# Final normalisation after the last layer rebuilt on per-token statistics, trailing loads and gain work dropped, and the SSD off-diagonal step split in two

A Trainium2 kernel in raw Bass, reviewed for correctness before it was run.

## The reference

~~~python
import math
import jax, jax.numpy as jnp
from jax import lax
import numpy as np
D_MODEL = 1024
BATCH = 1
SEQ = 256
DEPTH = 2
DEC_BATCH = 1
DEC_SEQ = 512
PAST_LEN = 128
N_MEM = 256
HY_WIDTH = 512
HY_CONV = 3
HY_EMB = 33
HY_BANDS = (HY_EMB - 1) // 2
HY_ORDER = 64
HY_DECAY_TARGET = 1e-2
HY_FAST_PCT = 0.3
HY_SLOW_PCT = 1.5
SSM_WIDTH = 512
SSM_HEAD_DIM = 64
SSM_HEADS = SSM_WIDTH // SSM_HEAD_DIM
SSM_GROUPS = 2
SSM_STATE = 128
SSM_CONV = 5
SSM_CHUNK = 128
BC_WIDTH = SSM_GROUPS * SSM_STATE
XBC_WIDTH = SSM_WIDTH + 2 * BC_WIDTH
MIX_WIDTH = HY_WIDTH + SSM_WIDTH
IN_WIDTH = 3 * HY_WIDTH + SSM_WIDTH + XBC_WIDTH + 2 * SSM_HEADS
XA_HEADS = 4
XA_HEAD_DIM = D_MODEL // XA_HEADS
D_FF = 4 * D_MODEL
EPS = 1e-5
kernel_name = "hyena_ssd_parallel_encoder"
f32 = jnp.float32
def rmsnorm(x, w):
    xf = x.astype(f32)
    y = xf * lax.rsqrt(jnp.mean(xf * xf, axis=-1, keepdims=True) + EPS) * w.astype(f32)
    return y.astype(x.dtype)
def centred_dwconv(x, w, b):
    K = w.shape[0]
    pad = K // 2
    L = x.shape[1]
    xp = jnp.pad(x, ((0, 0), (pad, pad), (0, 0)))
    return sum(xp[:, k:k + L] * w[k] for k in range(K)) + b
def hyena_filters(L, fw1, fb1, fw2, fb2, fw3, fb3, freq):
    t = jnp.linspace(0.0, 1.0, L, dtype=f32)[:, None]
    w = (2.0 * math.pi / L) * jnp.arange(L, dtype=f32)[:, None]
    f = jnp.linspace(1e-4, HY_BANDS - 1, HY_BANDS, dtype=f32)[None, :]
    feats = jnp.concatenate([t, jnp.cos(f * w), -jnp.sin(f * w)], axis=-1)
    fr = freq.astype(f32)
    h = jnp.sin(fr * (feats @ fw1.astype(f32) + fb1.astype(f32)))
    h = jnp.sin(fr * (h @ fw2.astype(f32) + fb2.astype(f32)))
    h = (h @ fw3.astype(f32) + fb3.astype(f32)).reshape(L, 2, HY_WIDTH)
    max_decay = math.log(HY_DECAY_TARGET) / HY_FAST_PCT
    min_decay = math.log(HY_DECAY_TARGET) / HY_SLOW_PCT
    deltas = jnp.abs(jnp.linspace(min_decay, max_decay, HY_WIDTH, dtype=f32))
    h = h * jnp.exp(-t * deltas)[:, None, :]
    return h[:, 0], h[:, 1]
def bidir_long_conv(u, h_fwd, h_bwd):
    L = u.shape[1]
    k = jnp.concatenate([h_fwd, jnp.zeros((1, h_fwd.shape[1]), f32), h_bwd[:0:-1]], axis=0)
    kf = jnp.fft.rfft(k, n=2 * L, axis=0)
    uf = jnp.fft.rfft(u.astype(f32), n=2 * L, axis=1)
    return jnp.fft.irfft(uf * kf[None], n=2 * L, axis=1)[:, :L]
def segsum_exp(a):
    q = a.shape[-1]
    cs = jnp.cumsum(a, axis=-1)
    diff = cs[..., :, None] - cs[..., None, :]
    mask = jnp.tril(jnp.ones((q, q), dtype=bool))
    return jnp.where(mask, jnp.exp(jnp.where(mask, diff, 0.0)), 0.0)
def ssd_scan(x, dt, A, B, C):
    b, l, h, p = x.shape
    g, n = B.shape[2], B.shape[3]
    r = h // g
    q = SSM_CHUNK
    c = l // q
    xd = (x.astype(f32) * dt[..., None]).reshape(b, c, q, g, r, p)
    dA = (dt * A.astype(f32)).reshape(b, c, q, g, r).transpose(0, 3, 4, 1, 2)
    Bc = B.astype(f32).reshape(b, c, q, g, n)
    Cc = C.astype(f32).reshape(b, c, q, g, n)
    a_cs = jnp.cumsum(dA, axis=-1)
    Lmat = segsum_exp(dA)
    cb = jnp.einsum("bclgn,bcsgn->bgcls", Cc, Bc)
    y_diag = jnp.einsum("bgrcls,bcsgrp->bclgrp", cb[:, :, None] * Lmat, xd)
    decay_states = jnp.exp(a_cs[..., -1:] - a_cs)
    states = jnp.einsum("bcsgn,bgrcs,bcsgrp->bcgrpn", Bc, decay_states, xd)
    chunk_decay = jnp.exp(a_cs[..., -1])
    def step(hstate, inp):
        s, d = inp
        return hstate * d[..., None, None] + s, hstate
    h0 = jnp.zeros((b, g, r, p, n), f32)
    _, prev = lax.scan(step, h0, (jnp.moveaxis(states, 1, 0), jnp.moveaxis(chunk_decay, -1, 0)))
    prev = jnp.moveaxis(prev, 0, 1)
    y_off = jnp.einsum("bclgn,bcgrpn,bgrcl->bclgrp", Cc, prev, jnp.exp(a_cs))
    return (y_diag + y_off).reshape(b, l, h, p)
def hybrid_mixer(u, p, i):
    b, L, _ = u.shape
    proj = u @ p["w_in"][i]
    o1 = 3 * HY_WIDTH
    o2 = o1 + SSM_WIDTH
    o3 = o2 + XBC_WIDTH
    hy = centred_dwconv(proj[..., :o1], p["hy_conv_w"][i], p["hy_conv_b"][i])
    x0, x1, v = jnp.split(hy, 3, axis=-1)
    h_fwd, h_bwd = hyena_filters(L, p["hy_fw1"][i], p["hy_fb1"][i], p["hy_fw2"][i], p["hy_fb2"][i],
                                 p["hy_fw3"][i], p["hy_fb3"][i], p["hy_sin_freq"][i])
    z = (v * x1).astype(f32)
    z = bidir_long_conv(z, h_fwd, h_bwd) + z * p["hy_bias"][i].astype(f32)
    y_hy = rmsnorm(x0.astype(f32) * z, p["hy_norm"][i])
    gate = proj[..., o1:o2]
    xbc = jax.nn.silu(centred_dwconv(proj[..., o2:o3], p["ssm_conv_w"][i], p["ssm_conv_b"][i]))
    xs = xbc[..., :SSM_WIDTH].reshape(b, L, SSM_HEADS, SSM_HEAD_DIM)
    Bm = xbc[..., SSM_WIDTH:SSM_WIDTH + BC_WIDTH].reshape(b, L, SSM_GROUPS, SSM_STATE)
    Cm = xbc[..., SSM_WIDTH + BC_WIDTH:].reshape(b, L, SSM_GROUPS, SSM_STATE)
    dt = jax.nn.softplus(proj[..., o3:].astype(f32).reshape(b, L, 2, SSM_HEADS)
                         + p["ssm_dt_bias"][i].astype(f32))
    A = -jnp.exp(p["ssm_A_log"][i].astype(f32))
    y_f = ssd_scan(xs, dt[:, :, 0], A[0], Bm, Cm)
    y_b = ssd_scan(xs[:, ::-1], dt[:, ::-1, 1], A[1], Bm[:, ::-1], Cm[:, ::-1])[:, ::-1]
    y_ssm = y_f + y_b + xs.astype(f32) * p["ssm_D"][i].astype(f32)[:, None]
    y_ssm = rmsnorm(y_ssm.reshape(b, L, SSM_WIDTH) * jax.nn.silu(gate.astype(f32)), p["ssm_norm"][i])
    y = jnp.concatenate([y_hy, y_ssm], axis=-1).astype(u.dtype)
    return y @ p["w_out"][i]
def memory_cross_attention(u, mem_n, w_q, w_kv, w_o):
    b, L, _ = u.shape
    m = mem_n.shape[1]
    q = (u @ w_q).reshape(b, L, XA_HEADS, XA_HEAD_DIM)
    kv = (mem_n @ w_kv).reshape(b, m, 2, XA_HEADS, XA_HEAD_DIM)
    k, v = kv[:, :, 0], kv[:, :, 1]
    s = jnp.einsum("bqhd,bkhd->bhqk", q.astype(f32), k.astype(f32)) * (XA_HEAD_DIM ** -0.5)
    a = jax.nn.softmax(s, axis=-1)
    o = jnp.einsum("bhqk,bkhd->bqhd", a, v.astype(f32)).reshape(b, L, D_MODEL).astype(u.dtype)
    return o @ w_o
def trunk(x, mem, p):
    for i in range(DEPTH):
        x = x + hybrid_mixer(rmsnorm(x, p["norm_mix"][i]), p, i).astype(x.dtype)
        x = x + memory_cross_attention(rmsnorm(x, p["norm_xattn"][i]), rmsnorm(mem, p["norm_mem"][i]),
                                       p["w_q"][i], p["w_kv"][i], p["w_o"][i]).astype(x.dtype)
        hdn = rmsnorm(x, p["norm_mlp"][i]) @ p["w_up"][i]
        x = x + (jnp.square(jax.nn.relu(hdn)) @ p["w_down"][i]).astype(x.dtype)
    return rmsnorm(x, p["norm_final"])
def setup_inputs(seed: int = 0) -> dict:
    key = jax.random.key(seed)
    ks = iter(jax.random.split(key, 40))
    def nrm(shape, scale):
        return scale * jax.random.normal(next(ks), shape, f32)
    def gain(shape):
        return 1.0 + nrm(shape, 0.02)
    dt0 = jnp.exp(jax.random.uniform(next(ks), (DEPTH, 2, SSM_HEADS), f32, math.log(1e-3), math.log(1e-1)))
    dt_bias = dt0 + jnp.log(-jnp.expm1(-dt0))
    a_log = jnp.log(jax.random.uniform(next(ks), (DEPTH, 2, SSM_HEADS), f32, 1.0, 16.0))
    return {
        "x_prompt": nrm((BATCH, SEQ, D_MODEL), 1.0),
        "x_sample": nrm((DEC_BATCH, DEC_SEQ, D_MODEL), 1.0),
        "mem_prompt": nrm((BATCH, N_MEM, D_MODEL), 1.0),
        "mem_sample": nrm((DEC_BATCH, N_MEM, D_MODEL), 1.0),
        "norm_mix": gain((DEPTH, D_MODEL)),
        "w_in": nrm((DEPTH, D_MODEL, IN_WIDTH), D_MODEL ** -0.5),
        "hy_conv_w": nrm((DEPTH, HY_CONV, 3 * HY_WIDTH), HY_CONV ** -0.5),
        "hy_conv_b": nrm((DEPTH, 3 * HY_WIDTH), 0.02),
        "hy_fw1": nrm((DEPTH, HY_EMB, HY_ORDER), HY_EMB ** -0.5),
        "hy_fb1": nrm((DEPTH, HY_ORDER), 0.02),
        "hy_fw2": nrm((DEPTH, HY_ORDER, HY_ORDER), HY_ORDER ** -0.5),
        "hy_fb2": nrm((DEPTH, HY_ORDER), 0.02),
        "hy_fw3": nrm((DEPTH, HY_ORDER, 2 * HY_WIDTH), HY_ORDER ** -0.5),
        "hy_fb3": nrm((DEPTH, 2 * HY_WIDTH), 0.02),
        "hy_sin_freq": gain((DEPTH, HY_ORDER)),
        "hy_bias": nrm((DEPTH, HY_WIDTH), 0.1),
        "hy_norm": gain((DEPTH, HY_WIDTH)),
        "ssm_conv_w": nrm((DEPTH, SSM_CONV, XBC_WIDTH), SSM_CONV ** -0.5),
        "ssm_conv_b": nrm((DEPTH, XBC_WIDTH), 0.02),
        "ssm_dt_bias": dt_bias,
        "ssm_A_log": a_log,
        "ssm_D": gain((DEPTH, SSM_HEADS)),
        "ssm_norm": gain((DEPTH, SSM_WIDTH)),
        "w_out": nrm((DEPTH, MIX_WIDTH, D_MODEL), MIX_WIDTH ** -0.5),
        "norm_xattn": gain((DEPTH, D_MODEL)),
        "norm_mem": gain((DEPTH, D_MODEL)),
        "w_q": nrm((DEPTH, D_MODEL, D_MODEL), D_MODEL ** -0.5),
        "w_kv": nrm((DEPTH, D_MODEL, 2 * D_MODEL), D_MODEL ** -0.5),
        "w_o": nrm((DEPTH, D_MODEL, D_MODEL), D_MODEL ** -0.5),
        "norm_mlp": gain((DEPTH, D_MODEL)),
        "w_up": nrm((DEPTH, D_MODEL, D_FF), D_MODEL ** -0.5),
        "w_down": nrm((DEPTH, D_FF, D_MODEL), D_FF ** -0.5),
        "norm_final": gain((D_MODEL,)),
    }
def reference(x_prompt, x_sample, mem_prompt, mem_sample, norm_mix, w_in, hy_conv_w, hy_conv_b,
              hy_fw1, hy_fb1, hy_fw2, hy_fb2, hy_fw3, hy_fb3, hy_sin_freq, hy_bias, hy_norm,
              ssm_conv_w, ssm_conv_b, ssm_dt_bias, ssm_A_log, ssm_D, ssm_norm, w_out,
              norm_xattn, norm_mem, w_q, w_kv, w_o, norm_mlp, w_up, w_down, norm_final):
    p = dict(norm_mix=norm_mix, w_in=w_in, hy_conv_w=hy_conv_w, hy_conv_b=hy_conv_b,
             hy_fw1=hy_fw1, hy_fb1=hy_fb1, hy_fw2=hy_fw2, hy_fb2=hy_fb2, hy_fw3=hy_fw3, hy_fb3=hy_fb3,
             hy_sin_freq=hy_sin_freq, hy_bias=hy_bias, hy_norm=hy_norm,
             ssm_conv_w=ssm_conv_w, ssm_conv_b=ssm_conv_b, ssm_dt_bias=ssm_dt_bias, ssm_A_log=ssm_A_log,
             ssm_D=ssm_D, ssm_norm=ssm_norm, w_out=w_out,
             norm_xattn=norm_xattn, norm_mem=norm_mem, w_q=w_q, w_kv=w_kv, w_o=w_o,
             norm_mlp=norm_mlp, w_up=w_up, w_down=w_down, norm_final=norm_final)
    y_prompt = trunk(x_prompt, mem_prompt, p)
    y_sample = trunk(x_sample, mem_sample, p)
    return (y_prompt, y_sample)
_drawn_inputs = setup_inputs
def setup_inputs(seed=0):
    import zlib
    import numpy as np
    out = dict(_drawn_inputs(seed))
    spreads = {}
    factors = {'hy_sin_freq': 3.323,
     'hy_norm': 3.898,
     'ssm_D': 8.0,
     'ssm_norm': 3.972,
     'norm_xattn': 8.0,
     'norm_mem': 8.0,
     'norm_mlp': 2.688,
     'norm_final': 2.743}
    for name, (base, spread) in spreads.items():
        noise = np.random.default_rng([zlib.crc32(name.encode()), seed]).standard_normal(out[name].shape)
        drawn = base * np.exp(spread * noise) if base else spread * noise
        out[name] = __import__('jax').numpy.asarray(drawn.astype(out[name].dtype))
    for name, factor in factors.items():
        out[name] = (out[name] * factor).astype(out[name].dtype)
    return out
~~~

## The kernel before

This version passed the check below.

Parts that the change does not touch are left out, as marked.

~~~python
from contextlib import ExitStack
import numpy as np
import concourse.bass as bass
from concourse import mybir
F32 = mybir.dt.float32
F32R = mybir.dt.float32r
ALU = mybir.AluOpType
ACT = mybir.ActivationFunctionType
AX = mybir.AxisListType
P = 128
DEPTH = 2
D = 1024
KT = D // P
LP, LS = 256, 512
T = LP + LS
TT = T // P
NMEM = 256
M2 = 2 * NMEM
HY = 512
SSM = 512
HEADS = 8
GROUPS = 2
XH = 4
XD = D // XH
QUARTERS = 4
EPS = 1e-5
NEG = -1e30
SEQS = ((0, 2), (2, 6))
SEGS = ((0, LP), (LP, T))
C_IN, C_GATE, C_OUT, C_V0, C_K, C_V1, C_Q, C_O, C_MLP = 0, 20, 24, 32, 36, 44, 48, 56, 64
STREAM = C_MLP + 16 * QUARTERS
FAST = QUARTERS - 1
CH = STREAM - 8 * FAST
LOADS = CH // 2 + 2 * FAST
AHEAD = 2
T_IN, T_OUT, T_K, T_Q, T_O, T_MLP = 0, 20, 28, 36, 44, 52
TILES = T_MLP + 64 - 8 * FAST
HALF_T = T // 2
N_FEAT, N_WIN, N_FWD, N_INV = 0, 1, 4, 10
DFT = N_INV + 3
_off = 0
PAR = {}
# ... lines 43 to 48 left out
NPAR = _off
CONST = {n: i * P for i, n in enumerate(("ident", "upper", "lower", "maskf", "maskb", "ones"))}
# ... lines 51 to 56 left out
NCONST = CONST["eps"] + 1
TWO_PI = 2 * np.pi
PI_PARTS = []
# ... lines 60 to 65 left out
ROUND = 1.5 * 2 ** 23
# ... lines 67 to 73 left out
def build_trunk(nc, xT, memT, wstream, dft, fw3, params, consts, yT):
    ctx = ExitStack()
    with ctx:
        def sem(name):
            return ctx.enter_context(nc.semaphore(name))
        BASE = 16512
        TB = 4 * KT * T
# ... lines 81 to 94 left out
        X = place("X", [P, KT, T], oX)
# ... lines 96 to 198 left out
        G = [ctx.enter_context(nc.psum_tensor(f"G{i}", [P, 1024], F32)) for i in range(2)]
        M = [ctx.enter_context(nc.psum_tensor(f"M{i}", [P, 1024], F32)) for i in range(2)]
        PS, OUT_BANKS = (G[0], G[1], M[0]), (0, 1, 2, 1, 0, 1, 0, 1)
        MB = [M[0][:, 0:512], M[0][:, 512:1024], M[1][:, 0:512], M[1][:, 512:1024]]
        GB = [G[0][:, 0:512], G[0][:, 512:1024], G[1][:, 0:512], G[1][:, 512:1024]]
# ... lines 204 to 266 left out
        NORMS = 5
# ... lines 268 to 273 left out
        STEPS = ((0, 2, 3), (1, 5, 4), (0, 3, 4), (1, 4, 3), (0, 4, 5), (1, 3, 2), (0, 0, 1), (1, 1, 0))
        STARTS = (0, 1, 6, 7)
        NS = len(STEPS)
        TILE_ORDER = (0, 1, 4, 5, 2, 3)
        Z_TILES = (((3, 5), (2, 4)), ((3, 5), (2, 4)), ((0,), (1,)), ((1,), (0,)), ((2,), (5,)), ((4,), (3,)))
        K_BANKS, S_BANK, O_BANK = ((MB[0], MB[1]), (MB[2], MB[3])), MB[0], MB[1]
        Z_BANKS = ((GB[0], GB[1]), (GB[2], GB[3]))
        INV_SAMPLE = MB
        INV_PROMPT = [GB[j // 2][:, (j % 2) * 256:(j % 2) * 256 + 256] for j in range(4)]
        Y_BANKS = (GB[0], GB[1])
        B_BANKS = (MB[0], MB[1], MB[0])
# ... lines 285 to 290 left out
        def _(sp):
            g0 = CONST["g_first"]
            sp.dma_start(raw[:, 0, :], wstream[0]).then_inc(raw_in[0], 16)
            sp.dma_start(cst[:, g0:g0 + KT], consts[:, g0:g0 + KT]).then_inc(s_gain, 16)
            for k in range(KT):
                sp.dma_start(X[:, k, :], xT[k * P:(k + 1) * P, :]).then_inc(x_in[k], 16)
            sp.dma_start(raw[:, 1, :], wstream[1]).then_inc(raw_in[1], 16)
            sp.dma_start(cst[:, 0:g0], consts[:, 0:g0]).then_inc(s_cst, 16)
            sp.dma_start(cst[:, g0 + KT:], consts[:, g0 + KT:]).then_inc(s_cst, 16)
            sp.dma_start(par[:, :], params[0]).then_inc(s_par, 16)
            sp.wait_ge(lo_first, 4)
            def chunks(L, first, number):
                with sp.Fori(0, number // AHEAD) as i:
                    for s in range(AHEAD):
                        c = i * AHEAD + (first + s)
                        sp.wait_ge(hi_done, c * 2 + (L * CH * 2 + 2))
                        sp.dma_start(raw[:, s, :], wstream[c + (L * STREAM + AHEAD)]).then_inc(raw_in[s], 16)
            for L in range(DEPTH):
                sp.dma_start(ring[0:33, 0, 0:T], dft[N_FEAT][0:33, 0:T]).then_inc(ring_in[0], 16)
                chunks(L, 0, C_GATE + 2)
                sp.wait_ge(psum_free, L * TILES + 20 + 2)
                sp.dma_start(fw3_fwd, fw3[L][0:66, 0:HY]).then_inc(fw3_in, 16)
                sp.dma_start(fw3_bwd, fw3[L][0:66, HY:D]).then_inc(fw3_in, 16)
                sp.dma_start(acc[64:66, 0:T], dft[N_FEAT][64:66, 0:T]).then_inc(fw3_in, 16)
                for k in range(2):
                    c, w = L * CH + C_GATE + 2 + k, L * STREAM + C_GATE + 2 + k
# ... lines 317 to 320 left out
                    sp.wait_ge(hi_done, c * 2 + 2)
                    sp.dma_start(raw[:, k, :], wstream[w + AHEAD]).then_inc(raw_in[k], 16)
                for n in range(N_FWD, N_INV):
                    u = n - 2
# ... lines 325 to 335 left out
                for k in range(KT):
                    c = L * CH + C_OUT + k
                    sp.wait_ge(hi_done, c * 2 + 2)
                    sp.dma_start(raw[:, k % AHEAD, :], wstream[L * STREAM + C_OUT + k + AHEAD]).then_inc(raw_in[k % AHEAD], 16)
                    if k < 2:
                        sp.wait_ge(fw_mm, L * 6 + 6)
# ... lines 342 to 344 left out
                chunks(L, C_V0, C_MLP + 16 - C_V0)
                for q in range(1, QUARTERS):
                    U, w = (L * FAST + q - 1) * 4, L * STREAM + C_MLP + 16 * q
                    def pair(p, buf, arrived):
                        for row in range(2):
                            if p > 1:
                                sp.wait_ge(u_dlo, 4 * (U + p - 2) + 4)
                                sp.wait_ge(u_hi, 7 * (U + p - 2) + (6, 7)[row])
                            sp.dma_start(buf[:, row, :], wstream[w + 2 * p + row]).then_inc(arrived[row], 16)
                    if q == 1:
                        sp.wait_ge(c_lo, 28 * (L + 1))
                    else:
                        sp.wait_ge(u_dlo, 4 * U)
                        sp.wait_ge(u_hi, 7 * U)
                    pair(1, raw_b, raw_b_in)
                    pair(2, raw, raw_in)
                    pair(3, raw_b, raw_b_in)
                    pair(4, raw, raw_in)
                    for m in range(8):
                        c = L * CH + C_MLP + 8 + 8 * q + m
                        sp.wait_ge(hi_done, c * 2 + 2)
                        sp.dma_start(raw[:, m % 2, :], wstream[w + 8 + m + AHEAD]).then_inc(raw_in[m % 2], 16)
                sp.wait_ge(xg_mix, L * KT + 2 * KT)
                sp.dma_start(par[:, :], params[L + 1]).then_inc(s_par, 16)
            for k in range(KT):
                sp.wait_ge(out_r, k + 1)
                sp.dma_start(yT[k * P:(k + 1) * P, :], outs[:, k, :]).then_inc(out_done, 16)
            sp.wait_ge(out_done, KT * 16)
        @block.gpsimd
        def _(pool):
            def low_halves(L, c):
                for h in range(2):
                    part = slice(h * 512, (h + 1) * 512)
                    pool.wait_ge(neg_done, 2 * (L * CH + c - AHEAD) + h + 1)
                    low = wxl[:, part] if c == C_OUT + 2 else wlo[:, c % 2, part]
                    pool.dma_start(low, wstream[stream(L, c)][:, part],
                                   accum_op=ALU.add).then_inc(lo_in[c % 2][h], 16)
            for L in range(DEPTH):
                for c in range(0 if L else AHEAD, C_MLP + 16):
                    low_halves(L, c)
                for q in range(1, QUARTERS):
                    U, w = (L * FAST + q - 1) * 4, L * STREAM + C_MLP + 16 * q
# ... lines 387 to 397 left out
        def _(act):
            def split(s, c, halves=(0, 1)):
                for h in halves:
                    part = slice(h * 512, (h + 1) * 512)
                    act.wait_ge((half_used, chunk_used)[h], c + 1)
                    act.activation(wlo[:, s, part], raw[:, s, part], ACT.Copy, scale=-1.0).then_inc(neg_done, 1)
                    act.activation(whi[:, s, part], raw[:, s, part], ACT.Copy).then_inc(hi_done, 1)
            def high_part(L, c, halves=(0, 1)):
                s = (c + 2) % AHEAD
                act.wait_ge(raw_in[s], 16 * (L * LOADS + (c + 2) // AHEAD + 1))
                split(s, L * CH + c, halves)
            def gained(m, ready, dst_hi, gain, sq_n, square_first=False):
                act.wait_ge(*ready)
                if not square_first:
                    act.activation(dst_hi[:, m, :], X[:, m, :], ACT.Copy, scale=gain).then_inc(g_hi, 1)
                act.wait_ge(acc_step, sq_n + 1)
                act.activation(sq[:, 0:T], X[:, m, :], ACT.Square).then_inc(sq_done, 1)
                if square_first:
                    act.activation(dst_hi[:, m, :], X[:, m, :], ACT.Copy, scale=gain).then_inc(g_hi, 1)
            def std(value, cols=TT, load=False):
                if load:
                    act.preload_act_table(ACT.Sqrt)
                act.wait_ge(st_var, value)
                act.activation(stat[:, 1, 0:cols], stat[:, 0, 0:cols], ACT.Sqrt).then_inc(st_std, 1)
            def first_chunk(s):
                act.wait_ge(raw_in[s], 16)
                for h in range(2):
                    part = slice(h * 512, (h + 1) * 512)
# ... lines 426 to 428 left out
            for m in range(KT):
                act.wait_ge(x_in[m], 16)
                act.activation(A_hi[:, m, :], X[:, m, :], ACT.Copy, scale=c_("g_first", m, m + 1)).then_inc(g_hi, 1)
            first_chunk(1)
            for m in range(KT):
                act.activation(x_sq[:, m, :], X[:, m, :], ACT.Square).then_inc(pre_sq, 1)
            for L in range(DEPTH):
                act.wait_ge(s_par, L * 16 + 16)
                act.activation(wdt2[:, :, 0, :], par_("wdt", 0, 128).rearrange("p (k c) -> p k c", k=KT),
                               ACT.Copy).then_inc(wdt_h, 1)
                act.activation(negA[:, :], par_("alog", 0, 16), ACT.Exp).then_inc(wdt_h, 1)
                for j in range(20):
                    high_part(L, C_IN + j)
# ... lines 442 to 634 left out
                def first_up():
                    for m in range(8):
                        high_part(L, C_MLP + m)
                        if m == 0:
                            std(L * NORMS + 5, TT, True)
                        act.wait_ge(psum_free, L * TILES + T_MLP + m + 3)
                        act.activation(hidf[m % 2][:, :], relu[m % 2][:, :], ACT.Square).then_inc(h_sq, 1)
                        act.wait_ge(h_sq, L * 8 + (m + 1))
                        act.activation(B_hi[:, m, :], hidf[m % 2][:, :], ACT.Copy).then_inc(h_hi, 1)
# ... lines 644 to 653 left out
                def pair_neg(q, p, i):
                    arrived, k = arrival(q, p)
                    row, col = ((0, 0), (0, 1), (1, 1))[i]
                    act.wait_ge(arrived[row], 16 * (k + 1))
                    act.activation(w_low[i][:, :], quad(p, row, col), ACT.Copy, scale=-1.0).then_inc(u_neg[i], 1)
                def weight_high(q, j):
                    U, (p, n) = (L * FAST + q - 1) * 4, divmod(j, 7)
# ... lines 661 to 669 left out
                def fast_up(q):
                    U0 = (L * FAST + q - 1) * 4
                    for i in range(28):
# ... lines 673 to 677 left out
                        else:
                            s, part = part_of(i)
                            if i % 2 == 0:
                                act.wait_ge(raw_in[s], 16 * (L * LOADS + (C_MLP + 16) // 2 + 6 * (q - 1) + 2 + 1))
                            act.activation(wlo[:, s, part], raw[:, s, part], ACT.Copy, scale=-1.0).then_inc(neg_done, 1)
                            act.activation(whi[:, s, part], raw[:, s, part], ACT.Copy).then_inc(hi_done, 1)
                        if n in (0, 5, 6) and i < 21:
# ... lines 685 to 688 left out
                        if n == 1:
                            act.activation(p_five, bank[1][:, 0:HALF_T], ACT.Copy).then_inc(u_p5, 1)
                        if n == 4:
                            act.activation(h_buf[1], bank[0][:, 0:HALF_T], ACT.Relu).then_inc(u_c11, 1)
                            act.wait_ge(u_c11, U + 1)
                            act.activation(h_buf[1], h_buf[1], ACT.Square).then_inc(u_sq, 1)
                            act.wait_ge(u_sq, U + 1)
                        if n >= 3:
                            k, half, buf, ready = ((1, 1, 0, 1), (0, 0, 1, None), (0, 1, 0, 2), (1, 0, 1, 3))[n - 3]
                            if ready is not None:
                                act.wait_ge(u_h, 3 * U + ready)
                            act.activation(B_hi[:, 2 * (i // 7) + k, half * HALF_T:(half + 1) * HALF_T], h_buf[buf],
                                           ACT.Copy).then_inc(u_hh, 1)
                def mlp_down(q):
                    c = L * CH + C_MLP + 8 + 8 * q
                    for m in range(8):
                        s = m % 2
                        last = q == QUARTERS - 1
                        if q == 0 and m < 4:
                            combine(m)
                        if last and m == 7:
                            gained(m, (psum_free, L * TILES + (TILES - 8 + m + 3)), A_hi, par_("g_next", m), L * 24 + (16 + m), True)
                        if m < 6 or last:
                            first = (C_MLP + 8) // 2 if q == 0 else (C_MLP + 16) // 2 + 6 * (q - 1) + 2
                            act.wait_ge(raw_in[s], 16 * (L * LOADS + first + (m + 2) // 2 + 1))
                            split(s, c + m)
                        else:
                            for i in ((0, 1), (2,))[m - 6]:
                                pair_neg(q + 1, 0, i)
                            for h in range(2):
                                act.wait_ge((half_used, chunk_used)[h], c + m + 1)
                                weight_high(q + 1, 2 * s + h)
                        if last and m < 7:
                            gained(m, (psum_free, L * TILES + (TILES - 8 + m + 3)), A_hi, par_("g_next", m), L * 24 + (16 + m))
                first_up()
                mlp_down(0)
                for q in range(1, QUARTERS):
                    fast_up(q)
                    mlp_down(q)
            act.wait_ge(st_sum, DEPTH * NORMS + 1)
            act.activation(rbc[:, :], M[1][:, 256:1024], ACT.Sqrt, scale=1.0 / D, bias=c_("eps", 0, 1)).then_inc(st_std, 1)
        def blocks(pe, L, n):
            t, g = n // 2, n % 2
            tk = slice(t * P, (t + 1) * P)
            if n:
                pe.wait_ge(cb_c, L * 12 + n)
                pe.wait_ge(ssd_e, L * 24 + 2 * n)
            else:
                pe.wait_ge(wide_r, L * 2 + 2)
                pe.wait_ge(tab_r, L * 3 + 3)
                pe.wait_ge(x_c, L * 9 + 6)
                pe.wait_ge(silu_d, L * 16 + 16)
            pe.matmul(MB[0][:, 0:P], bcf[:, g, tk], bcf[:, 2 + g, tk], start=True, stop=True)
            for d in range(2):
                out = MB[2 + d].rearrange("p (h l) -> p h l", h=4)
                pe.matmul(out, group_r[:, n:n + 1].to_broadcast([P, P]), wide[:, d, :, :], start=True, stop=False)
                last = pe.matmul(out, ident_r[:, :], mask_r[:, d:d + 1, :].to_broadcast([P, 4, P]), start=False, stop=True)
            last.then_inc(ssd_mm, 1)
        def diag(pe, L, n):
# ... lines 748 to 767 left out
        def _(pe):
# ... lines 769 to 773 left out
            def half_in(c, s, h):
# ... lines 775 to 777 left out
                else:
                    pe.wait_ge(lo_in[s][h], c * 8 - 8 * s)
            def tile(c, slot, t, tp, src, ready=None, hook=None, cols=SEGS, ks=(0, KT), hook_at=None, aside=False, only=None):
                if ks[0] == 0:
                    pe.wait_ge(psum_free, t + 1)
                for k in range(*ks):
                    if k in (0, 4):
# ... lines 785 to 807 left out
                if ks[1] == KT and only != "high":
                    last.then_inc(chunk_used, 1)
            def stat_sum(cols=TT, squares=acc, bank=MB[0]):
                for t in range(cols):
                    last = mm(bank[:, t:t + 1], squares[:, t * P:(t + 1) * P], c_("ones", 0, 1), start=True, stop=True)
# ... lines 813 to 819 left out
            for L in range(DEPTH):
# ... lines 821 to 1131 left out
                for h in range(XH):
# ... lines 1133 to 1154 left out
                    if h == 0:
                        pe.wait_ge(psum_free, L * TILES + T_O + 2)
                    if h + 1 < XH:
                        pe.wait_ge(p_tc, L * 12 + (3 * h + 3))
# ... lines 1159 to 1177 left out
                def up(c, t, first):
                    for m in range(8):
                        hook = (lambda: stat_bcast(L * NORMS + 5, rcol)) if first and m == 1 else None
                        tile(c + m, m % 2, t + m, m % 2, xa, (xg_mlp, L * KT) if first and m == 0 else None, hook)
                        if first and m == 0:
                            pe.wait_ge(acc_step, L * 24 + 17)
                            stat_sum()
                def down(q):
# ... lines 1186 to 1188 left out
                def fast_up(q):
                    U0 = (L * FAST + q - 1) * 4
                    for p in range(4):
                        U, bank = U0 + p, (GB, MB)[p % 2]
                        for n, (src, b) in enumerate(((B11, 0), (T1, 1), (T3, 3), (T2, 2), (B21, 0), (B22, 1), (T4, 3))):
                            j = 7 * p + n
                            s, part = part_of(j)
                            if p == 0 and n == 0:
                                pe.wait_ge(psum_free, L * TILES + T_MLP + 16 + 8 * (q - 1) + 1)
                                pe.wait_ge(c_lo, 28 * (L + 1))
                            if p == 0 and n == 2:
                                pe.wait_ge(psum_free, L * TILES + T_MLP + 16 + 8 * (q - 1) + 2)
                            if p >= 2 and n < 4:
                                pe.wait_ge(*((u_c11, U - 1), (u_c, 3 * U - 3), (u_c, 3 * U - 2), (u_u1, U - 1))[n])
# ... lines 1203 to 1208 left out
                                pe.wait_ge(u_dlo, 4 * U + (1, 2, 3, None, 4)[n - 1])
                            out = bank[b][:, 0:HALF_T]
                            for k in range(4):
                                w = part.start + k * P
                                w_hi, w_lo = whi[:, s, w:w + P], wlo[:, s, w:w + P]
                                if n in (0, 4, 6):
                                    w_lo = w_low[n // 3][:, k * P:(k + 1) * P]
                                mm(out, w_hi, src[0][:, k, :], start=(n < 4 and k == 0), stop=False, skip_group_check=n > 3)
                                mm(out, w_hi, src[1][:, k, :], start=False, stop=False, skip_group_check=n > 3)
                                last = mm(out, w_lo, src[0][:, k, :], start=False, stop=(k == 3), skip_group_check=n > 3)
                            last.then_inc(u_mm, 1)
                    pe.wait_ge(u_c11, U0 + 3)
                    pe.wait_ge(u_c, 3 * U0 + 10)
                up(L * CH + C_MLP, L * TILES + T_MLP, True)
                down(0)
                for q in range(1, QUARTERS):
                    fast_up(q)
                    down(q)
            pe.wait_ge(acc_step, DEPTH * 24 + 1)
            for a, b in SEGS:
                last = mm(M[1][:, 256 + a:256 + b], c_("ones"), acc[:, a:b], start=True, stop=True)
            last.then_inc(st_sum, 1)
        @block.vector
        def _(dve):
            ch = Chain(dve, v_step)
            link = ch.link
            tt, ts, stt = dve.tensor_tensor, dve.tensor_scalar, dve.scalar_tensor_tensor
            def f(ap):
                return ap.bitcast(F32)
            def variance(value, cols=TT, scale=1.0 / D, bank=MB[0]):
                dve.wait_ge(st_sum, value)
                ts(stat[:, 0, 0:cols], bank[:, 0:cols], scale, EPS, ALU.mult, ALU.add).then_inc(st_var, 1)
            def one_over(value, r, cols=TT):
                dve.wait_ge(st_std, value)
                dve.reciprocal(r[:, 0:cols], stat[:, 1, 0:cols]).then_inc(st_rc, 1)
                dve.wait_ge(st_rc, value)
            def spread(value, dst, src=M[1][:, 256:1024]):
                dve.tensor_copy(dst[:, 0:src.shape[1]], src).then_inc(st_rbc, 1)
                dve.wait_ge(st_rbc, value)
            def statistics(value, spreads):
                variance(value)
                one_over(value, rcol)
                dve.wait_ge(st_bc, value)
                spread(spreads, rbc)
            def add_square(n, m):
                dve.wait_ge(sq_done, n + 1)
                if m == 0:
                    dve.tensor_copy(acc[:, 0:T], sq[:, 0:T]).then_inc(acc_step, 1)
                else:
                    tt(acc[:, 0:T], acc[:, 0:T], sq[:, 0:T], ALU.add).then_inc(acc_step, 1)
                dve.wait_ge(acc_step, n + 2)
            def residual(c, t, tp, m, dst=None, gain=None, ready=None, n_hi=None, n_sq=None, square_first=False):
                dve.wait_ge(chunk_used, c + 1)
                dve.wait_ge(psum_free, t + 2)
                tt(X[:, m, :], X[:, m, :], PS[tp][:, 256:1024], ALU.add).then_inc(psum_free, 1)
                if dst is None:
                    return
                dve.wait_ge(psum_free, t + 3)
                if square_first:
                    add_square(n_sq, m)
# ... lines 1269 to 1271 left out
                if not square_first:
                    add_square(n_sq, m)
            dve.memset(stat[:, 0, :], 0.0).then_inc(psum_free, 1)
            dve.memset(stat[:, 1, :], 0.0).then_inc(psum_free, 1)
            dve.memset(stat[:, 2, :], 0.0).then_inc(u_c, 1)
            dve.wait_ge(psum_free, 2)
            def first_low(s):
                for h in range(2):
# ... lines 1280 to 1283 left out
            for m in range(KT):
                dve.wait_ge(g_hi, m + 1)
                stt(out=A_lo[:, m, :], in0=X[:, m, :], scalar=c_("g_first", m, m + 1), in1=f(A_hi[:, m, :]),
                    op0=ALU.mult, op1=ALU.subtract).then_inc(xg_mix, 1)
            first_low(1)
            for m in range(1, KT):
# ... lines 1290 to 1293 left out
                else:
                    ins.then_inc(acc_step, 1)
                    dve.wait_ge(acc_step, 1)
            dve.wait_ge(s_cst, 32)
            for L in range(DEPTH):
# ... lines 1299 to 1301 left out
                for i in range(2):
                    link(dve.memset(pad[i][:, 0:2], 0.0))
                    link(dve.memset(pad[i][:, 2 + LP:4 + LP], 0.0))
                    link(dve.memset(pad[i][:, 4 + T:6 + T], 0.0))
                def conv(j, i, taps, w, bias, dst, unpadded=None):
                    dve.wait_ge(chunk_used, L * CH + (j + 1))
                    p = pad[i]
                    link(tt(p[:, 2:2 + LP], G[j % 2][:, 256:512], rbc[:, 0:LP], ALU.mult))
                    tt(p[:, 4 + LP:4 + T], G[j % 2][:, 512:1024], rbc[:, LP:T], ALU.mult).then_inc(psum_free, 1)
                    dve.wait_ge(psum_free, L * TILES + (j + 3))
                    n, first = T + 2, 2 - taps // 2
                    link(ts(dst[:, 0:n], p[:, first:first + n], w(0), bias, ALU.mult, ALU.add))
# ... lines 1314 to 1392 left out
                dve.tensor_copy(ident_r[:, :], ident).then_inc(tab_r, 1)
                dve.tensor_copy(mask_r[:, :, :].rearrange("p d l -> p (d l)"), c_("maskf", 0, 2 * P)).then_inc(tab_r, 1)
                dve.tensor_copy(group_r[:, :], c_("group", 0, 12)).then_inc(tab_r, 1)
                link(dve.memset(cum2[:, :, :], 0.0))
                project(6)
# ... lines 1398 to 1410 left out
                for d in range(2):
                    tt(wide[:, d, :, :], f(cumT[:, d:d + 1, :]).to_broadcast([P, 4, P]),
                       c_("head", 0, 4).rearrange("p (h l) -> p h l", l=1).to_broadcast([P, 4, P]), ALU.mult).then_inc(wide_r, 1)
                def weights(n):
                    t, g = n // 2, n % 2
# ... lines 1416 to 1440 left out
                    link(tt(a, a, b, ALU.add))
                    return stt(out=b, in0=b, scalar=-2.0, in1=a, op0=ALU.mult, op1=ALU.add)
                dve.wait_ge(cum_e, L * 3 + 3)
                link(tt(flat(wst), flat(wst), flat(dt_), ALU.mult))
                def heads(a):
                    return a.rearrange("p (h c) -> p h c", h=HEADS)
                def weighted(s):
                    d, t, _ = STEPS[s]
                    tt(heads(xw[s % 2][:, :]), heads(xtok[:, t, :]), over(wst[:, d, t, :], HEADS, 64),
                       ALU.mult).then_inc(xw_r, 1)
                def update(s):
                    d, t, _ = STEPS[s]
                    dve.wait_ge(st_mm, L * 8 + (s + 1))
                    h = hst[:, d, :]
                    if s not in STARTS:
                        link(tt(heads(h), heads(h), over(dec[:, d, t, :], HEADS, 64), ALU.mult))
                        tt(h, h, S_BANK, ALU.add).then_inc(h_up, 1)
                        dve.wait_ge(h_up, L * 8 + (s + 1))
                def take_off(s):
                    d, _, t = STEPS[s]
                    dve.wait_ge(off_mm, L * 8 + (s + 1))
                    tt(heads(tmp[:, :]), heads(O_BANK), over(ecum[:, d, t, :], HEADS, 64), ALU.mult).then_inc(off_f, 1)
                    dve.wait_ge(off_f, L * 8 + (s + 1))
                    tt(ysum[:, t, :], ysum[:, t, :], tmp[:, :], ALU.add).then_inc(off_add, 1)
                    dve.wait_ge(off_add, L * 8 + (s + 1))
                weighted(0)
                weighted(1)
                zs = zf[:, :, LP:T].rearrange("p j (s c) -> p j s c", s=4)
                zp = zf[:, :, 0:LP].rearrange("p j (s c) -> p j s c", s=2)
                link(pair(zs[:, :, 0, :], zs[:, :, 3, ::-1]))
                link(pair(zs[:, :, 2, :], zs[:, :, 1, ::-1]))
                link(pair(zs[:, :, 0, :], zs[:, :, 2, :]))
                link(pair(zs[:, :, 3, :], zs[:, :, 1, :]))
                pair(zp[:, :, 0, :], zp[:, :, 1, ::-1]).then_inc(fold_z, 1)
                dve.wait_ge(fw3_in, L * 48 + 48)
                tt(fw3_sum, fw3_fwd, fw3_bwd, ALU.add).then_inc(fw3_r, 1)
                dve.wait_ge(fw3_r, L * 2 + 1)
                tt(fw3_dif, fw3_fwd, fw3_bwd, ALU.subtract).then_inc(fw3_r, 1)
                for s in range(NS):
                    update(s)
                    if s + 2 < NS:
                        weighted(s + 2)
                    if s >= 1:
                        take_off(s - 1)
                take_off(NS - 1)
                for i, t in enumerate((2, 3, 4, 5, 0, 1)):
                    dve.wait_ge(f_mm, L * 8 + (3 + i))
                    if i == 0:
                        dve.wait_ge(win_in, L * 48 + 48)
                    part = win[:, i // 2, (i % 2) * HY:(i % 2 + 1) * HY]
                    both = (hpa, hpb)[t in (1, 4, 5)][:, (2, 2, 0, 1, 0, 1)[t], :, :]
                    ins = tt(both, G[1 - i % 2][:, :].rearrange("p (a b) -> p a b", a=2),
                             part.rearrange("p (a b) -> p a b", a=1).to_broadcast([P, 2, HY]), ALU.mult)
                    if t in (0, 2):
                        link(ins)
                        ins = tt(hp(t, 0)[0:1, :], hp(t, 0)[0:1, :], hp(t, 1)[0:1, :], ALU.add)
                    ins.then_inc(f_h, 1)
                    dve.wait_ge(gate_ev, L * TT + (i + 1))
                    tt(ysum[:, i, :], ysum[:, i, :], gate[:, i, :], ALU.mult).then_inc(yg_r, 1)
                dve.wait_ge(f_h, L * TT + TT)
                link(tt(sq[:, 0:HY], hp(2, 0), hp(3, 0), ALU.add))
                link(tt(sq[:, 0:HY], sq[:, 0:HY], hp(4, 0), ALU.add))
                tt(sq[:, 0:HY], sq[:, 0:HY], hp(5, 0), ALU.add).then_inc(alt_r, 1)
                tt(rbc[:, 0:HY], hp(0, 0), hp(1, 0), ALU.add).then_inc(alt_r, 1)
                dve.wait_ge(yg_s, L * TT + TT)
                ts(stat[:, 3, 0:TT], stat[:, 2, 0:TT], 1.0 / SSM, EPS, ALU.mult, ALU.add).then_inc(ys_v, 1)
                dve.wait_ge(ys_q, L + 1)
                dve.reciprocal(stat[:, 2, 0:TT], stat[:, 1, 0:TT]).then_inc(ys_r, 1)
                def spectrum(j):
                    bk, tile = Z_BANKS[j % 2], TILE_ORDER[j]
# ... lines 1511 to 1557 left out
                one_over(L * NORMS + 2, rcol)
                dve.wait_ge(st_bc, L * NORMS + 2)
                def scaled(j):
                    stt(out=yf[:, j, :], in0=yf[:, j, :], scalar=par_("hnorm", j), in1=M[1][:, 256:1024],
# ... lines 1562 to 1667 left out
                def fast_up(q):
                    U0 = (L * FAST + q - 1) * 4
                    for i in range(28):
                        U, n = U0 + i // 7, i % 7
                        bank = (GB, MB)[i // 7 % 2]
                        def hidden(h):
                            dve.wait_ge(u_c, 3 * U + h + 1)
                            buf = h_buf[h // 3]
                            stt(out=buf, in0=buf, scalar=0.0, in1=buf, op0=ALU.max, op1=ALU.mult).then_inc(u_h, 1)
                        def hidden_low(k, half, buf, order):
                            dve.wait_ge(u_hh, 4 * U + order + 1)
# ... lines 1679 to 1696 left out
                        if n == 6:
                            dve.wait_ge(u_hl, 4 * U + 2)
                            tt(h_buf[1], p_one, bank[3][:, 0:HALF_T], ALU.add).then_inc(u_c, 1)
                            hidden(3)
                        if i < 24:
                            weight_low(q, i + 4)
                        if n >= 3:
                            hidden_low(*((1, 1, 0, 0), (0, 0, 1, 1), (0, 1, 0, 2), (1, 0, 1, 3))[n - 3])
                def mlp_down(q):
                    c, t = L * CH + C_MLP + 8 + 8 * q, L * TILES + T_MLP + 8 + 8 * q
                    for m in range(8):
                        if q == 0 and m < 4:
                            combine(m)
                        if q < QUARTERS - 1 and m == 6:
                            weight_low(q + 1, 0)
                        if q < QUARTERS - 1 and m == 7:
                            weight_low(q + 1, 1)
                            weight_low(q + 1, 2)
                        if q == QUARTERS - 1:
                            residual(c + m, t + m, m % 2, m, xa, par_("g_next", m), xg_mix,
                                     L * 24 + (24 + m), L * 24 + (16 + m), m == 7)
                        else:
                            residual(c + m, t + m, m % 2, m)
                    if q < QUARTERS - 1:
                        weight_low(q + 1, 3)
                statistics(L * NORMS + 5, L * 4 + 4)
                mlp_up(L * CH + C_MLP, L * TILES + T_MLP, L * 8)
                mlp_down(0)
                for q in range(1, QUARTERS):
                    fast_up(q)
                    mlp_down(q)
            dve.wait_ge(st_std, DEPTH * NORMS + 1)
            dve.reciprocal(rbc[:, :], rbc[:, :]).then_inc(st_rc, 1)
            dve.wait_ge(st_rc, DEPTH * NORMS + 1)
            dve.wait_ge(s_par, DEPTH * 16 + 16)
            for k in range(KT):
                stt(out=outs[:, k, :], in0=X[:, k, :], scalar=par_("g_next", k), in1=rbc[:, :],
                    op0=ALU.mult, op1=ALU.mult).then_inc(out_r, 1)
def tiles_of(w):
    k, m = w.shape
    return w.reshape(k // P, P, m // P, P).transpose(2, 1, 0, 3).reshape(m // P, P, k)
def rows_of(w):
    return w.reshape(4, 2, P, 512).transpose(0, 2, 1, 3).reshape(4, P, D)
def weight_stream(i):
    out = []
    for n in range(DEPTH):
        w_in, w_kv, up, down = i["w_in"][n], i["w_kv"][n], i["w_up"][n], i["w_down"][n]
        hy = tiles_of(w_in[:, 0:3 * HY])
        out += list(tiles_of(w_in[:, 3 * HY + SSM:3 * HY + SSM + 1024]))
        out += [hy[t] for j in range(4) for t in (4 + j, 8 + j)] + [hy[j] for j in range(4)]
        out += list(rows_of(w_in[:, 3 * HY:3 * HY + SSM]))
        out += list(tiles_of(np.concatenate([i["w_out"][n][HY:], i["w_out"][n][:HY]])))
        out += list(rows_of(w_kv[:, D:D + 512])) + list(tiles_of(w_kv[:, 0:D])) + list(rows_of(w_kv[:, D + 512:]))
        out += list(tiles_of(i["w_q"][n])) + list(tiles_of(i["w_o"][n]))
        for q in range(QUARTERS):
# ... lines 1752 to 1874 left out
def kernel(**inputs):
# ... lines 1876 to 1888 left out
    args = [nc.dram_tensor(n, a.shape, F32, kind="ExternalInput").ap() for n, a in arrays.items()]
    yT = nc.dram_tensor("yT", (D, T), F32, kind="ExternalOutput").ap()
# ... lines 1891 to 1895 left out
~~~

## The change

After the last layer there is no next mixer to feed. The change therefore drops the gained copy of X, the two weight loads past the end of the stream and the last reload of `par`. The final RMS norm now uses the column-statistics path of the other norms: sums per token in `MB[0]`, a square root and reciprocal over six columns, and a broadcast into `M[1]` that the output multiply reads directly. The sum is taken in two passes, first over `acc` (feature blocks 0 to 6) and then over `sq` (block 7), so that most of it no longer waits for the last square. In the SSD loop the scaling of `O_BANK` moves ahead of `weighted(s + 2)`, which frees the bank sooner and fills the gap before the add.

~~~diff
--- before.py
+++ after.py
@@ -359,14 +359,15 @@
                     pair(1, raw_b, raw_b_in)
                     pair(2, raw, raw_in)
                     pair(3, raw_b, raw_b_in)
                     pair(4, raw, raw_in)
-                    for m in range(8):
+                    for m in range(6 if L == DEPTH - 1 and q == QUARTERS - 1 else 8):
                         c = L * CH + C_MLP + 8 + 8 * q + m
                         sp.wait_ge(hi_done, c * 2 + 2)
                         sp.dma_start(raw[:, m % 2, :], wstream[w + 8 + m + AHEAD]).then_inc(raw_in[m % 2], 16)
-                sp.wait_ge(xg_mix, L * KT + 2 * KT)
-                sp.dma_start(par[:, :], params[L + 1]).then_inc(s_par, 16)
+                if L < DEPTH - 1:
+                    sp.wait_ge(xg_mix, L * KT + 2 * KT)
+                    sp.dma_start(par[:, :], params[L + 1]).then_inc(s_par, 16)
             for k in range(KT):
                 sp.wait_ge(out_r, k + 1)
                 sp.dma_start(yT[k * P:(k + 1) * P, :], outs[:, k, :]).then_inc(out_done, 16)
             sp.wait_ge(out_done, KT * 16)
@@ -703,8 +704,16 @@
                     c = L * CH + C_MLP + 8 + 8 * q
                     for m in range(8):
                         s = m % 2
                         last = q == QUARTERS - 1
+                        if last and L == DEPTH - 1:
+                            if m < 6:
+                                act.wait_ge(raw_in[s], 16 * (L * LOADS + (C_MLP + 16) // 2 + 6 * (q - 1) + 2 + (m + 2) // 2 + 1))
+                                split(s, c + m)
+                            act.wait_ge(psum_free, L * TILES + (TILES - 8 + m + 3))
+                            act.wait_ge(acc_step, L * 24 + (16 + m) + 1)
+                            act.activation(sq[:, 0:T], X[:, m, :], ACT.Square).then_inc(sq_done, 1)
+                            continue
                         if q == 0 and m < 4:
                             combine(m)
                         if last and m == 7:
                             gained(m, (psum_free, L * TILES + (TILES - 8 + m + 3)), A_hi, par_("g_next", m), L * 24 + (16 + m), True)
@@ -724,10 +733,9 @@
                 mlp_down(0)
                 for q in range(1, QUARTERS):
                     fast_up(q)
                     mlp_down(q)
-            act.wait_ge(st_sum, DEPTH * NORMS + 1)
-            act.activation(rbc[:, :], M[1][:, 256:1024], ACT.Sqrt, scale=1.0 / D, bias=c_("eps", 0, 1)).then_inc(st_std, 1)
+            std(DEPTH * NORMS + 1)
         def blocks(pe, L, n):
             t, g = n // 2, n % 2
             tk = slice(t * P, (t + 1) * P)
             if n:
@@ -1223,12 +1231,17 @@
                 down(0)
                 for q in range(1, QUARTERS):
                     fast_up(q)
                     down(q)
-            pe.wait_ge(acc_step, DEPTH * 24 + 1)
-            for a, b in SEGS:
-                last = mm(M[1][:, 256 + a:256 + b], c_("ones"), acc[:, a:b], start=True, stop=True)
+            pe.wait_ge(acc_step, DEPTH * 24)
+            for t in range(TT):
+                mm(MB[0][:, t:t + 1], acc[:, t * P:(t + 1) * P], c_("ones", 0, 1), start=True, stop=True)
+            pe.wait_ge(sq_done, DEPTH * 24)
+            for t in range(TT):
+                last = mm(MB[0][:, t:t + 1], sq[:, t * P:(t + 1) * P], c_("ones", 0, 1), start=False, stop=True,
+                          skip_group_check=True)
             last.then_inc(st_sum, 1)
+            stat_bcast(DEPTH * NORMS + 1, rcol)
         @block.vector
         def _(dve):
             ch = Chain(dve, v_step)
             link = ch.link
@@ -1455,12 +1468,14 @@
                     if s not in STARTS:
                         link(tt(heads(h), heads(h), over(dec[:, d, t, :], HEADS, 64), ALU.mult))
                         tt(h, h, S_BANK, ALU.add).then_inc(h_up, 1)
                         dve.wait_ge(h_up, L * 8 + (s + 1))
-                def take_off(s):
+                def scale_off(s):
                     d, _, t = STEPS[s]
                     dve.wait_ge(off_mm, L * 8 + (s + 1))
                     tt(heads(tmp[:, :]), heads(O_BANK), over(ecum[:, d, t, :], HEADS, 64), ALU.mult).then_inc(off_f, 1)
+                def take_off(s):
+                    t = STEPS[s][2]
                     dve.wait_ge(off_f, L * 8 + (s + 1))
                     tt(ysum[:, t, :], ysum[:, t, :], tmp[:, :], ALU.add).then_inc(off_add, 1)
                     dve.wait_ge(off_add, L * 8 + (s + 1))
                 weighted(0)
@@ -1477,12 +1492,15 @@
                 dve.wait_ge(fw3_r, L * 2 + 1)
                 tt(fw3_dif, fw3_fwd, fw3_bwd, ALU.subtract).then_inc(fw3_r, 1)
                 for s in range(NS):
                     update(s)
+                    if s >= 1:
+                        scale_off(s - 1)
                     if s + 2 < NS:
                         weighted(s + 2)
                     if s >= 1:
                         take_off(s - 1)
+                scale_off(NS - 1)
                 take_off(NS - 1)
                 for i, t in enumerate((2, 3, 4, 5, 0, 1)):
                     dve.wait_ge(f_mm, L * 8 + (3 + i))
                     if i == 0:
@@ -1711,9 +1729,13 @@
                             weight_low(q + 1, 0)
                         if q < QUARTERS - 1 and m == 7:
                             weight_low(q + 1, 1)
                             weight_low(q + 1, 2)
-                        if q == QUARTERS - 1:
+                        if q == QUARTERS - 1 and L == DEPTH - 1:
+                            residual(c + m, t + m, m % 2, m)
+                            if m < KT - 1:
+                                add_square(L * 24 + 16 + m, m)
+                        elif q == QUARTERS - 1:
                             residual(c + m, t + m, m % 2, m, xa, par_("g_next", m), xg_mix,
                                      L * 24 + (24 + m), L * 24 + (16 + m), m == 7)
                         else:
                             residual(c + m, t + m, m % 2, m)
@@ -1724,14 +1746,13 @@
                 mlp_down(0)
                 for q in range(1, QUARTERS):
                     fast_up(q)
                     mlp_down(q)
-            dve.wait_ge(st_std, DEPTH * NORMS + 1)
-            dve.reciprocal(rbc[:, :], rbc[:, :]).then_inc(st_rc, 1)
-            dve.wait_ge(st_rc, DEPTH * NORMS + 1)
-            dve.wait_ge(s_par, DEPTH * 16 + 16)
+            variance(DEPTH * NORMS + 1)
+            one_over(DEPTH * NORMS + 1, rcol)
+            dve.wait_ge(st_bc, DEPTH * NORMS + 1)
             for k in range(KT):
-                stt(out=outs[:, k, :], in0=X[:, k, :], scalar=par_("g_next", k), in1=rbc[:, :],
+                stt(out=outs[:, k, :], in0=X[:, k, :], scalar=par_("g_next", k), in1=M[1][:, 256:1024],
                     op0=ALU.mult, op1=ALU.mult).then_inc(out_r, 1)
 def tiles_of(w):
     k, m = w.shape
     return w.reshape(k // P, P, m // P, P).transpose(2, 1, 0, 3).reshape(m // P, P, k)
~~~

## The check

The check is the build for the chip, then a run in the instruction-level simulator with its race detector on. The run must end, and the outputs must be finite and agree with the reference within bounds. The ways it can end:

A. it passes
B. a data race: two accesses to the same memory (SBUF, PSUM or DRAM) that nothing orders, a PSUM bank conflict among them
C. a semaphore race: a wait that different increments can meet, or an increment or clear that is not ordered with a wait and can change what the wait sees
D. deadlock or hang: instructions wait on each other for ever, whether the build finds the cycle, the simulator stops, or the run times out
E. NaN or inf turns up in an output or on the way
F. wrong values: finite, but they differ from the reference by more than the check allows
G. a read of memory that was never written or still holds another tile's data, or an access out of bounds
H. the build refuses the kernel: no space, an operand or instruction that the hardware rules do not allow, or a check of the builder such as low-precision accumulation
I. the chip stops the program with an error

## The review, before the run

**Least trusted: the two-pass sum in `MB[0]`.**

The first pass runs six matmuls into columns 0 to 5 of one PSUM bank. Each is `mm(MB[0][:, t:t+1], acc[...], c_("ones", 0, 1), start=True, stop=True)`. The second pass adds `sq` with `start=False` and `skip_group_check=True`.

The Trainium skill's page "PSUM — Partial Sum Buffer" says that a first-flagged matmul clears the written bits of the whole 2 KiB bank on the quadrants it writes. The data stay. Each output covers 128 partitions, so all four quadrants are hit.

- t=0 sets the bit of column 0; t=1 clears the bank and sets column 1; this repeats up to t=5.
- After the pass all six sums are in place, but only column 5 has its bit set.
- In the second pass, t=0 to 4 find clear bits and overwrite; only t=5 adds.

Columns 0 to 4 (tokens 0 to 639) then hold the squares of feature block 7 alone, 128 of 1024 features. With `scale=1.0 / D` the variance is about one eighth, so the output is about 2.8 times too large. That covers all of `y_prompt` and the first 384 of 512 sample tokens. Everything stays finite and positive.

`skip_group_check` silences only the group check. `stat_sum` uses the same start flags safely because it never adds afterwards. `fast_up` adds with `start=False`, but each of its banks has a single start, over the same columns.

**Counts at the tail**
- `acc_step`: 1 at the start. `add_square(L * 24 + 16 + m, m)` for m=0..6 ends with n=46, so the count is 48. PE waits `DEPTH * 24` = 48, and ACT's m=7 square also waits 48. Safe.
- `sq_done`: the m=7 square makes it 48, which PE waits for before reading `sq`. Nothing writes `sq` or `acc` later.
- `psum_free`: ACT waits `TILES - 8 + m + 3`, which is residual m's own increment, so X is ready. The `dst is None` return in `residual` comes after that increment.
- `st_sum`, `st_var`, `st_std`, `st_rc`, `st_bc`: five per layer, then 11. PE's `stat_bcast` waits for the reciprocal and DVE waits `st_bc`. No cycle.

**Dropped loads**
- For q=3, m<6 loads wstream offsets C_MLP+58 to C_MLP+63, the last chunk. ACT splits six times to match. Chunks m=6 and m=7 were the next layer's, and Pool has no layer 2 to run.
- `xg_mix` stops at 16 and `s_par` at 32. The waits for 24 and 48 were removed with them.
- The final gain is now `g_next` of `params[1]` instead of `params[2]`. The packing is not shown. `norm_final` is the natural content of `params[1]`, but this is a second, smaller risk of wrong values.

**PSUM reuse and races**
- Reads of `MB[0]` in the last `fast_up` precede DVE's `acc_step` increments. ACT's reads precede its `sq_done`, which DVE waits for. PE's writes are ordered after both.
- The `down` tiles use `G`, so there is no bank conflict with `MB[0]`.
- DVE's last `stt` takes one PSUM operand, `M[1][:, 256:1024]`, as `scaled` already does.
- `outs` is written after `st_bc`, hence after PE's reads of `acc`, `sq` and `rcol`.

**SSD split**
- `tmp` is written by `scale_off(s-1)` and read by `take_off(s-1)` behind `off_f`. It is rewritten only after `off_add`.
- `scale_off(s-1)` now precedes `weighted(s+2)`. A cycle would need PE to run state step s+2 before off step s-1. That step needs `update(s+1)`, which followed `take_off(s-1)` in the old order too, so no new deadlock arises.

**Build**: the shapes match `stat_sum` and the keyword is already in use.

A 8%, B 3%, C 1%, D 2%, E 1%, F 82%, G 1%, H 2%, I 0%.

Forecast: F

## The result

The version gave wrong values.

~~~text
output 0 (1, 256, 1024): relative error 1.874e+00 (under 2e-2 is asked for); farthest at (0, 146, 538): 36.271728515625 for 12.276433944702148
output 1 (1, 512, 1024): relative error 1.650e+00 (under 2e-2 is asked for); farthest at (0, 17, 639): -39.303768157958984 for -12.262167930603027
~~~

## The repair

A later version passed the same check. Against the failing version:

~~~diff
--- before.py
+++ after.py
@@ -1227,24 +1227,23 @@
                             last.then_inc(u_mm, 1)
                     pe.wait_ge(u_c11, U0 + 3)
                     pe.wait_ge(u_c, 3 * U0 + 10)
                 up(L * CH + C_MLP, L * TILES + T_MLP, True)
                 down(0)
                 for q in range(1, QUARTERS):
                     fast_up(q)
                     down(q)
             pe.wait_ge(acc_step, DEPTH * 24)
-            for t in range(TT):
-                mm(MB[0][:, t:t + 1], acc[:, t * P:(t + 1) * P], c_("ones", 0, 1), start=True, stop=True)
             pe.wait_ge(sq_done, DEPTH * 24)
             for t in range(TT):
-                last = mm(MB[0][:, t:t + 1], sq[:, t * P:(t + 1) * P], c_("ones", 0, 1), start=False, stop=True,
-                          skip_group_check=True)
+                for squares in (acc, sq):
+                    last = mm(MB[0][:, t:t + 1], squares[:, t * P:(t + 1) * P], c_("ones", 0, 1), start=squares is acc,
+                              stop=squares is sq)
             last.then_inc(st_sum, 1)
             stat_bcast(DEPTH * NORMS + 1, rcol)
         @block.vector
         def _(dve):
             ch = Chain(dve, v_step)
             link = ch.link
             tt, ts, stt = dve.tensor_tensor, dve.tensor_scalar, dve.scalar_tensor_tensor
             def f(ap):
                 return ap.bitcast(F32)
~~~

## Why

The fault is the two-pass sum that PE makes after the last layer. The first pass runs `mm(MB[0][:, t:t + 1], acc[...], c_("ones", 0, 1), start=True, stop=True)` for `t` from 0 to 5. The second pass runs the same six columns over `sq` with `start=False`. All twelve matmuls write into one PSUM bank, `MB[0]`.

A start flag clears the written bits of the whole bank on every quadrant that the output touches, and leaves the data outside that output alone. Each output here spans 128 partitions, so all four quadrants are cleared each time.

Count it out for the first pass:
- t=0 sets the bit of column 0.
- t=1 clears the bank and sets column 1. The same happens at each later trip.
- After t=5 all six sums lie in the bank, and only column 5 still has its bit.

In the second pass, trips 0 to 4 meet clear bits and overwrite. Trip 5 meets a set bit and adds. Columns 0 to 4 therefore hold only `sq`, the squares of feature block 7, which is 128 of 1024 features. Column 5 holds the full sum.

`variance(DEPTH * NORMS + 1)` still multiplies by `1.0 / D`. The variance of tokens 0 to 639 is then about an eighth of what it should be, and the output about √8 ≈ 2.83 times too large.

The message fits:
- 36.27 / 12.276 is 2.95, and 39.30 / 12.262 is 3.21, each with the right sign. Squared, they are 8.7 and 10.3, so block 7 held about 11% and 10% of those tokens' squares.
- Losing block 7 instead, and keeping blocks 0 to 6, would give only about √(8/7) ≈ 1.07.
- Both worst tokens, 146 of the prompt and 17 of the sample, lie in overwritten columns.
- All of output 0 is affected, but only 384 of the 512 tokens of output 1. If the relative error is a ratio of norms, the second should be about √0.75 ≈ 0.87 of the first. 1.650 / 1.874 is 0.88. How the check computes it is not shown.

The repair makes the loop over `t` the outer one. For each column it issues `acc` with `start=squares is acc` and, directly after it, `sq` with `start` false. Nothing clears the bank between the two, so the bit of column `t` is set when the second matmul arrives, and it adds. The next trip's start clears that bit, but column `t` is finished and its data stay. This cures the fault.

`pe.wait_ge(sq_done, DEPTH * 24)` now stands before the whole loop. It has to come ahead of trip 0's matmul over `sq`; placed before the loop, it lets no part of the sum run ahead of the last square.

The new `stop` flags describe the group properly but are not what restores the sum. Dropping `skip_group_check=True` does not restore it either; going by its name, that argument had kept the group check from applying to the second pass.

The repair touches no other lines. The dropped loads, the gain taken from `par_("g_next", k)`, the direct read of `M[1][:, 256:1024]` and the split into `scale_off` and `take_off` are all in the version that passed, so none of them was at fault.

No run prints the contents of `MB[0]`. The second pass without `skip_group_check` was not run.

## On a chip

Yes, a trn2 chip should go wrong in the same way and raise no error, though this kernel was not run on one. The Trainium skill's page "PSUM — Partial Sum Buffer" reports, as measured on trn2, that a first-flagged matmul clears the bits of its whole 2 KiB bank on the quadrants written, and that a later unflagged matmul then overwrites a partial sum whose bit was cleared.

## The review in hindsight

The review named the fault and the right letter. The step that decided it was following the written bits through all six trips, ending in "After the pass all six sums are in place, but only column 5 has its bit set", and so in "t=0 to 4 find clear bits and overwrite; only t=5 adds."

It also gave the size, "about 2.8 times too large", and the tokens hit. The factors 2.95 and 3.21 and the positions of the worst elements bear both out.

It compared two other uses of the same flags, `stat_sum` and `fast_up`, and said why each is safe. That separates the fault from a pattern that only looks alike.

The second risk it kept open, the final gain coming from `params[1]`, proved harmless: the repair leaves that line alone and the later version passed. The packing was not printed, so leaving it open was fair.

## What to carry to other kernels

When a sum in PSUM is split into passes, write down the written bits of the whole bank after every start flag, not just those of the columns addressed. For several columns of one bank that are each started and later added to, check that no other start in that bank and those quadrants falls between a column's first matmul and its last add; the repair gets this by finishing column by column. Flags that are safe where each column gets a single matmul can stop being safe once a second pass adds to them. Where `skip_group_check=True` is set, the bits have to be followed by hand.
